# A change to a kernel

A Trainium2 kernel in raw Bass. Each change is traced through the code before it is run; then its result is given, and at the end why.

## The inputs

From the reference program:

~~~python
D_MODEL = 1024
BATCH = 1
SEQ = 512
DEPTH = 2
DEC_BATCH = 1
DEC_SEQ = 32
PAST_LEN = 1024
CHUNK = 64
HEAD_DIM = 64
A_HEADS = D_MODEL // 256
A_V_DIM = 2 * HEAD_DIM
A_WIDTH = A_HEADS * A_V_DIM
R_HEADS = D_MODEL // 256
R_KEY_DIM = HEAD_DIM
R_V_DIM = HEAD_DIM
R_WIDTH = R_HEADS * R_V_DIM
C_WIDTH = D_MODEL // 4
CONV_WIDTH = 31
MIX_WIDTH = A_WIDTH + R_WIDTH + C_WIDTH
_IN_COLS = [A_HEADS * 2 * HEAD_DIM, A_HEADS * 2 * HEAD_DIM, A_WIDTH,
            R_HEADS * R_KEY_DIM, R_HEADS * R_KEY_DIM, R_WIDTH, R_WIDTH, 2 * C_WIDTH]
IN_WIDTH = sum(_IN_COLS)
IN_SPLITS = [sum(_IN_COLS[:i + 1]) for i in range(len(_IN_COLS) - 1)]
N_BUCKETS = 32
MAX_DISTANCE = 128
Q_BLOCK = 128
ROPE_BASE = 10000.0
N_EXPERTS = 16
N_GROUPS = 4
EXPERTS_PER_GROUP = N_EXPERTS // N_GROUPS
TOP_K = 2
D_EXPERT = 512
PLE_DIM = 256
ALPHA = (2 * DEPTH) ** 0.25
BETA = (8 * DEPTH) ** -0.25
LN_EPS = 1e-5
NEG_INF = -1e30
kernel_name = "hybrid_streaming_encoder_step"
~~~

The reference program's inputs, by name, type and shape:

~~~text
x_prompt: float32 [1, 512, 1024]
x_sample: float32 [1, 32, 1024]
p_prompt: float32 [2, 1, 512, 256]
p_sample: float32 [2, 1, 32, 256]
cache_k: float32 [2, 1, 1024, 4, 128]
cache_v: float32 [2, 1, 1024, 4, 128]
state_ret: float32 [2, 1, 4, 64, 64]
state_conv: float32 [2, 1, 30, 256]
ln_emb_g: float32 [1024]
ln_emb_b: float32 [1024]
rel_bias: float32 [32, 4]
w_router: float32 [1024, 16]
b_router: float32 [16]
w_in: float32 [2, 1024, 3072]
lam_q1: float32 [2, 64]
lam_k1: float32 [2, 64]
lam_q2: float32 [2, 64]
lam_k2: float32 [2, 64]
subln_g: float32 [2, 128]
dw_w: float32 [2, 31, 256]
dw_b: float32 [2, 256]
conv_ln_g: float32 [2, 256]
conv_ln_b: float32 [2, 256]
w_out: float32 [2, 1024, 1024]
ln1_g: float32 [2, 1024]
ln1_b: float32 [2, 1024]
w_exp_gate: float32 [2, 16, 1024, 512]
w_exp_up: float32 [2, 16, 1024, 512]
w_exp_down: float32 [2, 16, 512, 1024]
ln2_g: float32 [2, 1024]
ln2_b: float32 [2, 1024]
w_ple_gate: float32 [2, 1024, 1024]
b_ple_gate: float32 [2, 1024]
w_ple_proj: float32 [2, 256, 1024]
~~~

## The kernel

This version passes the check below. Parts that the changes do not touch are left out, as marked.

~~~python
from contextlib import ExitStack
import numpy as np
import concourse.bass as bass
from concourse import mybir
F32 = mybir.dt.float32
I32 = mybir.dt.int32
ALU = mybir.AluOpType
ACT = mybir.ActivationFunctionType
X = mybir.AxisListType.X
P = 128
D = 1024
DEPTH = 2
SEQ, DEC = 512, 32
TOK = SEQ + DEC
TILES = 5
PAST = 1024
NKEY = PAST + DEC
H = 4
HD = 64
VD = 128
CW = 31
CH = 256
NE = 16
FF = 512
PLE = 256
KC = D // P
ALPHA = (2 * DEPTH) ** 0.25
EPS = 1e-5
NEG = -1e30
CHUNK = 64
MAXBLK = (2 * TOK - NE) // P + NE
MINBLK = -(-2 * TOK // P)
UPAD = (CW - 1) + SEQ + (CW - 1) + DEC
UOUT = UPAD - (CW - 1)
USAMP = SEQ + CW - 1
SLOTS = 6
REL0 = PAST + DEC - 1
NREL = 1184
GROUPS = (2, 5, 0, 1, 3, 4)
PIECES = [(g, t, half) for g in (3, 4) for t in range(TILES) for half in range(2)]
ATT_STEPS = 4 * 4 + 3
def pieces(u):
    return PIECES[u:] if u == ATT_STEPS - 1 else PIECES[u:u + 1]
ROWS = [P] * 4 + [DEC]
def span(t):
    return slice(t * P, t * P + ROWS[t])
FEATURE_BLOCKS = {5: (2, 0, 3, 1), 0: (0, 1, 2, 3), 1: (0, 1, 2, 3)}
HALF = TOK // 2
EARLY_PP = 2
# ... lines 50 to 81 left out
    for n, key in enumerate(keys + late, 7):
# ... lines 83 to 86 left out
WHERE, BANK_USES = bank_plan()
UNITS = [("in", g, k) for g in GROUPS for k in range(2)]
UNITS += [("ck", 0), ("ck", 1), ("cv", 0), ("cv", 1)]
UNITS += [("wo", n, k) for n in range(2) for k in range(2)]
BEFORE_BLOCKS = len(UNITS)
UNITS += [("pg", n, k) for n in range(2) for k in range(2)]
UNIT_AT = {u: (n % SLOTS, n // SLOTS) for n, u in enumerate(UNITS)}
SLOT_USES = len(UNITS) // SLOTS
assert len(UNITS) % SLOTS == 0
BLOCK_UNITS = [("gate", 0), ("gate", 1), ("up", 0), ("up", 1), ("down", 0), ("down", 1)]
BLOCK_SLOT = {u: (BEFORE_BLOCKS + n) % SLOTS for n, u in enumerate(BLOCK_UNITS)}
ROOTS = ["conv"] + [("att", i) for i in range(4)] + ["ret", "samp"]
ROOTS += [("ln1", t) for t in range(TILES)] + [("ln2", t) for t in range(TILES)]
ROOT_AT = {k: n for n, k in enumerate(ROOTS)}
TURNS = [(rows, t) for rows in ("conv", "ret") for t in range(TILES)]
UNITS_ATT = [(i, h) for i in range(4) for h in range(H)]
# ... lines 103 to 143 left out
def encoder_step(nc, a, o, c):
    ctx = ExitStack()
    with ctx:
        def sb(name, shape, dt=F32):
            return ctx.enter_context(nc.sbuf_tensor(name, list(shape), dt))
        def sem(name):
            return ctx.enter_context(nc.semaphore(name))
        psum = ctx.enter_context(nc.psum_tensor("psum", [P, 8, 512], F32))
# ... lines 152 to 154 left out
        xT = sb("xT", [P, KC, TOK])
        bias_p = sb("bias_p", [P, H, 512])
        bias_s = sb("bias_s", [P, NKEY])
        region = sb("region", [P, 23730])
        def part(at, *shape):
            n = int(np.prod(shape))
            ap = region[:, at:at + n]
            if len(shape) == 2:
                ap = ap.rearrange("p (a b) -> p a b", a=shape[0])
            elif len(shape) == 3:
                ap = ap.rearrange("p (a b c) -> p a b c", a=shape[0], b=shape[1])
            return ap, at + n
# ... lines 167 to 188 left out
        c_tok, at = part(at, TILES, CH)
# ... lines 190 to 206 left out
        xe, at = part(at, D)
        xeT, at = part(at, KC, P)
        sg, at = part(at, 512)
        hb, at = part(at, 512)
        hT, at = part(at, 4, P)
        ye, at = part(at, D)
        lgT = region[0:NE, at + 16 * 80:at + 16 * 80 + TOK]
        rt, at = part(at, 24, 80)
        assert at <= 23730, at
        at = 2 * D
        b_rows, at = part(at, 3, 512)
        b_rev, at = part(at, H, 512)
        bs_rev, at = part(at, NKEY)
        flip, at = part(at, 2, P)
        boh, at = part(at, NREL)
        relb, at = part(at, H)
        assert at <= zero_at
        zero, _ = part(zero_at, D)
        ident = sb("ident", [P, P])
        before = sb("before", [P, P])
        ones = sb("ones", [P, P])
# ... lines 228 to 246 left out
        st = sb("st", [P, 2, 6])
        mv = sb("mv", [P, TILES, 2])
# ... lines 249 to 258 left out
        XG = nc.dram_tensor("expert_rows", (MAXBLK * P, D), F32)
        BS = nc.dram_tensor("bias_rows", (H, NREL), F32)
# ... lines 261 to 263 left out
        free = [sem(f"bank_free{i}") for i in range(8)]
# ... lines 265 to 290 left out
        sig_done = sem("sig_done")
        u_done = sem("u_done")
        conv_done = sem("conv_done")
        rot_done = sem("rot_done")
        rkd_done = sem("rkd_done")
        r_done = sem("ret_state_done")
        rg_done = sem("ret_gate_done")
        inner_done = sem("inner_done")
        ret_done = sem("ret_done")
        cln_done = sem("conv_norm_done")
        conv_act = sem("conv_act")
        lam_ask = sem("lam_ask")
        lam_got = sem("lam_got")
        g_full = {3: sem("rot_input_full"), 4: sem("ret_value_full")}
        g_used = {3: sem("rot_input_used"), 4: sem("ret_value_used")}
        s_full = sem("score_full")
        s_used = sem("score_used")
        s_max = sem("score_max")
        p_exp = sem("prob_exp")
# ... lines 310 to 338 left out
        assigned = sem("assigned")
# ... lines 340 to 364 left out
        def use(key):
            return WHERE[key][0]
        def B(key):
            return bank[WHERE[key][0]]
        def taken(l, key):
            b, n = WHERE[key]
            return l * BANK_USES[b] + n
        def slot(u):
            s = UNIT_AT[u][0] if u in UNIT_AT else BLOCK_SLOT[u]
            return ring[:, s, :, :]
        def loads(l, u):
            return l * SLOT_USES + UNIT_AT[u][1]
        def root_no(l, key):
            return TILES + l * len(ROOTS) + ROOT_AT[key]
        block = ctx.enter_context(nc.Block())
        @block.sync
        def _(sp_):
            e = sp_
            def hold(signal, count):
                e.wait_ge(signal, count)
                e.sem_inc(sp_pass, 1)
# ... lines 386 to 409 left out
            def one(ap):
                return ap.rearrange("p l c n -> p (l c) n")
# ... lines 412 to 425 left out
            with e.Fori(0, DEPTH) as l:
                L = bass.ds(l, 1)
# ... lines 428 to 508 left out
                def part_of(name, k, le):
                    for n in range(2):
                        u = (name, n)
                        s = BLOCK_SLOT[u]
                        src = {"gate": wg, "up": wu, "down": wd}[name]
                        done = {"gate": gate_full, "up": up_full, "down": dn_full[n]}[name]
                        hold(done, base + k + 1)
                        e.dma_start(ring[:, s, :, :], one(src[:, le, n, :, :])).then_inc(b_full[s], 16)
                def rows_of(k, src):
                    hold(xe_turned, base + k + 1)
                    e.dma_start(xe, src).then_inc(xe_full, 16)
                def expert(k):
                    return bass.ds(l * NE + e.value_load(ctl[0:1, bass.ds(k + 2, 1)], min_val=0, max_val=NE - 1), 1)
# ... lines 522 to 552 left out
            def root(number, cols):
                pl.wait_ge(root_ask, number + 1)
                pl.tensor_tensor(rr[:, 0:cols], rq[:, 0:cols], half[:, 0:cols], ALU.pow).then_inc(root_got, 1)
# ... lines 556 to 593 left out
        def rows_out(pe, l, i):
            pe.wait_ge(o_done, 4 * l + i + 1 + 1)
            for h in range(H):
                m = pe.transpose(bank[6 + i % 2][:, h * P:(h + 1) * P], o_tok[:, i % 2, h * P:(h + 1) * P], ident[:])
            m.then_inc(oT_full, 1)
        @block.tensor
        def _(pe):
            def room(l, key):
                b = use(key)
                pe.wait_ge(free[b], taken(l, key) + 1)
            def turned(l, key):
                pe.wait_ge(free[use(key)], taken(l, key) + 1 + 1)
            def turn_tile(l, name, ready, t):
                pe.wait_ge(ready, TILES * l + t + 1)
                for s in range(2):
                    key = (name, t, s)
                    room(l, key)
                    if t == 4:
                        pe.sem_inc(pe_pass, 1)
                    for q in range(4):
                        m = pe.transpose(B(key)[:, q * ROWS[t]:(q + 1) * ROWS[t]],
                                         x[0:ROWS[t], t, (4 * s + q) * P:(4 * s + q + 1) * P],
                                         ident[0:ROWS[t], 0:ROWS[t]])
                    m.then_inc(full[use(key)], 1)
# ... lines 618 to 625 left out
            for n in range(3):
                w = min(512, NKEY - 512 * n)
                pe.matmul(bank[4 + n][:, 0:w], flip[:, 1, :], bs_rev[:, 512 * n:512 * n + w], start=True, stop=True).then_inc(bias_ps, 1)
            pe.wait_ge(bias_done, 7)
            pe.wait_ge(consts_in, 16 * 9)
            with pe.Fori(0, DEPTH) as l:
# ... lines 632 to 679 left out
                    for s in range(2):
                        m = pe.transpose(B(key)[0:ROWS[t], s * P:(s + 1) * P], cT[:, s, c0:c0 + ROWS[t]], ident[:])
                    m.then_inc(full[use(key)], 1)
                room(l, ("tail",))
                for n, end in enumerate((CW - 1 + SEQ, UPAD)):
                    for s in range(2):
                        m = pe.transpose(B(("tail",))[0:CW - 1, (2 * n + s) * P:(2 * n + s + 1) * P], uT[:, s, end - (CW - 1):end], ident[:])
                m.then_inc(full[use(("tail",))], 1)
                turned(l, ("tail",))
                turned(l, ("ktok", 4))
                n_att = len(UNITS_ATT)
                for u in range(ATT_STEPS):
                    if u < n_att:
                        i, h = UNITS_ATT[u]
                        if u >= 1:
                            pe.wait_ge(s_used, n_att * l + u)
                        nk = (i + 1) * P
                        for m2 in range(2):
                            r = slice(HD * m2, HD * m2 + HD)
# ... lines 699 to 830 left out
                def logits(t):
                    for s in range(2):
                        turned(l, ("x1", t, s))
                    key = ("logT", t)
                    room(l, key)
                    pe.sem_inc(pe_pass, 1)
                    for kc in range(KC):
                        m = pe.matmul(B(key)[0:NE, 0:ROWS[t]], w_rt[:, kc, :], xT[:, kc, span(t)], start=kc == 0, stop=kc == KC - 1)
                    m.then_inc(full[use(key)], 1)
                def product(t, n):
                    key = ("wo", t, n)
                    room(l, key)
                    for kc in range(KC):
                        u = ("wo", n, kc // 4)
                        if t == 0 and kc % 4 == 0:
                            pe.wait_ge(w_full[UNIT_AT[u][0]], 16 * (loads(l, u) + 1))
                        m = pe.matmul(B(key)[0:ROWS[t], :], mixT[kc][:, span(t)], slot(u)[:, kc % 4, :], start=kc == 0, stop=kc == KC - 1)
                    m.then_inc(full[use(key)], 1)
# ... lines 849 to 902 left out
                def project(t):
                    turned(l, ("pT", t))
                    for n in range(2):
                        key = ("pp", t, n)
                        room(l, key)
                        for s in range(2):
                            m = pe.matmul(B(key)[0:ROWS[t], :], pleT[:, s, span(t)], wp[:, s, n * 512:(n + 1) * 512], start=s == 0, stop=s == 1)
                        m.then_inc(full[use(key)], 1)
                for t in range(EARLY_PP):
                    project(t)
                pe.wait_ge(assigned, l + 1)
                key = ("rank",)
                room(l, key)
                for t in range(TILES):
                    for j in range(t + 1):
                        m = pe.matmul(B(key)[:, NE * t:NE * t + NE], ones[:] if j < t else before[:], rt[:, 0, NE * j:NE * j + NE], start=j == 0, stop=j == t)
                for j in range(TILES):
                    m = pe.matmul(B(key)[:, NE * TILES:NE * TILES + NE], ones[:], rt[:, 0, NE * j:NE * j + NE], start=j == 0, stop=j == TILES - 1)
                m.then_inc(full[use(key)], 1)
                for t in range(EARLY_PP, TILES):
                    project(t)
                turned(l, ("rank",))
                turned(l, ("pp", 4, 1))
                pe.wait_ge(routed, l + 1)
                pe.sem_inc(pe_pass, 1)
                base = pe.value_load(ctl[0:1, 0:1], min_val=0, max_val=MAXBLK * (DEPTH - 1))
                mid = pe.value_load(ctl[0:1, 1:2], min_val=MINBLK - 2, max_val=MAXBLK - 2)
                def turn_rows(k):
                    pe.wait_ge(xe_full, 16 * (base + k + 1))
                    for q in range(KC):
                        m = pe.transpose(bank[q // 4][:, (q % 4) * P:(q % 4 + 1) * P], xe[:, q * P:(q + 1) * P], ident[:])
                    m.then_inc(xe_turned, 1)
                def into_expert(k, name, b, used, done):
                    pe.wait_ge(used, base + k + 1)
                    for kc in range(KC):
                        s = BLOCK_SLOT[(name, kc // 4)]
                        if kc % 4 == 0:
                            pe.wait_ge(b_full[s], 16 * (base + k + 1))
                        m = pe.matmul(bank[b][:, :], xeT[:, kc, :], ring[:, s, kc % 4, :], start=kc == 0, stop=kc == KC - 1)
                    m.then_inc(done, 1)
                def gate(k):
                    pe.wait_ge(xeT_done, 2 * (base + k + 1))
                    into_expert(k, "gate", 2, silu_done, gate_full)
                def up(k):
                    into_expert(k, "up", 3, h_done, up_full)
                def turn_hidden(k):
                    pe.wait_ge(h_done, base + k + 1 + 1)
                    for q in range(4):
                        m = pe.transpose(bank[4 + 3 * (q // 2)][:, (q % 2) * P:(q % 2 + 1) * P], hb[:, q * P:(q + 1) * P], ident[:])
                    m.then_inc(hT_full, 1)
                def down(k):
                    pe.wait_ge(hT_done, 2 * (base + k + 1))
                    pe.wait_ge(ye_done, 2 * (base + k) + 1)
                    for n in range(2):
                        s = BLOCK_SLOT[("down", n)]
                        pe.wait_ge(b_full[s], 16 * (base + k + 1))
                        for q in range(4):
                            m = pe.matmul(bank[5 + n][:, :], hT[:, q, :], ring[:, s, q, :], start=q == 0, stop=q == 3)
                        m.then_inc(dn_full[n], 1)
# ... lines 962 to 978 left out
                turn_tile(l, "x2", x2_ready, 0)
# ... lines 980 to 992 left out
                            turn_tile(l, "x2", x2_ready, t + 1)
# ... lines 994 to 996 left out
        def values(sc, l, i):
            sc.wait_ge(pv_full, len(UNITS_ATT) * l + 4 * i + 4)
            if i >= 2:
                sc.wait_ge(oT_full, 4 * l + i - 1)
            sc.wait_ge(o_done, 4 * l + i + 1)
            for h in range(H):
                c = slice(h * VD, (h + 1) * VD)
                sc.activation(o_tok[:, i % 2, c], bank[6 + i % 2][:, c], ACT.Square, accum_out=sq4[:, h:h + 1])
            sc.drain()
            sc.activation(o_tok[:, i % 2, :], bank[6 + i % 2][:, :], ACT.Copy).then_inc(sq_done, 1)
        def gates(sc, l, t):
            for n in range(2):
                sc.wait_ge(pg_sum, 2 * (TILES * l + t) + n + 1)
                sc.activation(xe[0:ROWS[t], n * 512:(n + 1) * 512], xe[0:ROWS[t], n * 512:(n + 1) * 512], ACT.Sigmoid).then_inc(pg_sig, 1)
        @block.scalar
        def _(sc):
            def filled(l, key):
                sc.wait_ge(full[use(key)], taken(l, key) + 1)
            def take(l, key, dst, src, func=ACT.Copy):
                filled(l, key)
                sc.activation(dst, src, func).then_inc(free[use(key)], 1)
            def quad(ap, r):
                return ap[:, 0:4 * r].rearrange("p (q r) -> p q r", q=4)
            for dst, src in ((boh[0:32], c["bucket"]), (relb[0:32], a["rel_bias"]), (flip, c["flip"])):
# ... lines 1021 to 1029 left out
            for n in range(3):
                w = min(512, NREL - 512 * n)
                sc.wait_ge(bias_ps, n + 1)
                sc.activation(b_rows[0:H, n, 0:w], bank[n][0:H, 0:w], ACT.Copy).then_inc(bias_row, 1)
            for h in range(H):
                sc.wait_ge(bias_ps, 4 + h)
                sc.activation(bias_p[:, h, :], bank[h][:, :], ACT.Copy).then_inc(bias_done, 1)
            for n in range(3):
                w = min(512, NKEY - 512 * n)
                sc.wait_ge(bias_ps, 8 + n)
                sc.activation(bias_s[:, 512 * n:512 * n + w], bank[4 + n][:, 0:w], ACT.Copy).then_inc(bias_done, 1)
            with sc.Fori(0, DEPTH) as l:
                def values_out(t):
                    key = ("in", 2, t)
                    take(l, key, v_tok[0:ROWS[t], t, :], B(key)[0:ROWS[t], :])
# ... lines 1045 to 1056 left out
                sc.wait_ge(lam_ask, l + 1)
                sc.activation(lam[:, 2:4], lam[:, 0:2], ACT.Exp).then_inc(lam_got, 1)
                for b in range(4):
                    for half in range(2):
                        key = ("in", 0, b, half)
                        take(l, key, qT[:, b, half * HALF:(half + 1) * HALF], B(key)[:, 0:HALF])
                for t in range(TILES):
                    key = ("ktok", t)
                    take(l, key, k_tok[0:ROWS[t], t, :], B(key)[0:ROWS[t], :])
                n_att = len(UNITS_ATT)
                def rows_in(i):
                    sc.wait_ge(oT_full, 4 * l + i + 1)
                    sc.activation(qT[:, :, span(i)], quad(bank[6 + i % 2], P), ACT.Copy).then_inc(oT_done, 1)
                for u in range(ATT_STEPS):
                    if u < n_att:
                        nk = (UNITS_ATT[u][0] + 1) * P
                        sc.wait_ge(s_max, n_att * l + u + 1)
                        for m2 in range(2):
                            m = sc.activation(pbuf[:, u % 3, m2, 0:nk], pbuf[:, u % 3, m2, 0:nk], ACT.Exp,
                                              bias=nmax[:, u % 3, m2:m2 + 1], accum_out=psm[:, u % 3, m2:m2 + 1])
                        m.then_inc(p_exp, 1)
                    for g, t, half in pieces(u):
# ... lines 1079 to 1082 left out
                        sc.wait_ge(g_full[4], TILES * l + t + 1)
                        sc.activation(rvg[0:ROWS[t], t, :], bank[3][0:ROWS[t], :], ACT.Copy).then_inc(g_used[4], 1)
                    if 2 <= u < n_att + 2:
                        w = u - 2
                        nk = (UNITS_ATT[w][0] + 1) * P
                        sc.wait_ge(pT_full, n_att * l + w + 1)
                        sc.activation(pT[:, w % 2, 0:nk], bank[4 + w % 2][:, 0:nk], ACT.Copy).then_inc(pT_done, 1)
                    if u >= 7 and (u - 7) % 4 == 0:
                        values(sc, l, (u - 7) // 4)
# ... lines 1092 to 1102 left out
                sc.activation(rvg[:, 0:4, CH:512], rvg[:, 0:4, CH:512], ACT.Silu)
                sc.activation(rvg[0:DEC, 4, CH:512], rvg[0:DEC, 4, CH:512], ACT.Silu).then_inc(rg_done, 1)
                for h in range(H):
                    for n in range(2):
                        sc.wait_ge(ck_full[n], H * l + h + 1)
                        sc.activation(kcT[:, h % 2, n * 512:(n + 1) * 512], bank[5 + n][:, :], ACT.Copy).then_inc(ck_done[n], 1)
                for n, (rows, t) in enumerate(TURNS):
                    r, f = ROWS[t], 4 if rows == "ret" else 6
                    sc.wait_ge(mt_full, len(TURNS) * l + n + 1)
                    sc.activation(xT[:, f:f + 2, span(t)], bank[5 + n % 2][:, 0:2 * r].rearrange("p (s r) -> p s r", s=2), ACT.Copy).then_inc(mt_done, 1)
                sc.wait_ge(ss_max, l + 1)
                for m2 in range(2):
                    m = sc.activation(sp[:, m2, :], sp[:, m2, :], ACT.Exp, bias=nmax[:, 0, m2:m2 + 1], accum_out=psm[:, 0, m2:m2 + 1])
                m.then_inc(ss_exp, 1)
                sc.wait_ge(sT_full, 3 * l + 1)
                sc.activation(spT[:, 0:4, :], quad(bank[0], P), ACT.Copy).then_inc(sT_done, 1)
                sc.wait_ge(sT_full, 3 * l + 3)
                sc.activation(spT[0:DEC, 8, :], bank[2][0:DEC, 0:P], ACT.Copy).then_inc(sT_done, 1)
                sc.wait_ge(soT_full, l + 1)
                sc.activation(qT[:, :, SEQ:TOK], quad(bank[4], DEC), ACT.Copy).then_inc(soT_done, 1)
                for t in range(TILES):
                    for s in range(2):
# ... lines 1125 to 1128 left out
                sc.wait_ge(rt_max, l + 1)
                sc.activation(rt[:, 3, :], rt[:, 1, :], ACT.Exp).then_inc(rt_exp, 1)
                for t in range(TILES):
                    key = ("pT", t)
# ... lines 1133 to 1141 left out
                mid = sc.value_load(ctl[0:1, 1:2], min_val=MINBLK - 2, max_val=MAXBLK - 2)
                def rows_half(k, first=False):
                    sc.wait_ge(xe_turned, base + k + 1 + 1)
                    if not first:
                        sc.wait_ge(up_full, base + k + 1)
                    sc.activation(xeT[:, 0:4, :], quad(bank[0], P), ACT.Copy).then_inc(xeT_done, 1)
                def silu(k):
                    sc.wait_ge(gate_full, base + k + 1 + 1)
                    sc.wait_ge(h_done, base + k + 1)
                    sc.activation(sg, bank[2][:, :], ACT.Silu).then_inc(silu_done, 1)
                def hidden_half(k):
                    sc.wait_ge(hT_full, base + k + 1)
                    sc.activation(hT[:, 0:2, :], bank[4][:, 0:2 * P].rearrange("p (q r) -> p q r", q=2), ACT.Copy).then_inc(hT_done, 1)
                def result(k, dst):
                    sc.wait_ge(dn_full[0], base + k + 1 + 1)
                    sc.wait_ge(y_out, 16 * (base + k) + 1)
                    sc.activation(ye[:, 0:512], bank[5][:, :], ACT.Copy).then_inc(ye_done, 1)
                    sc.wait_ge(ye_done, 2 * (base + k + 1) + 1)
                    sc.dma_start(dst, ye).then_inc(y_out, 16)
# ... lines 1161 to 1165 left out
                with sc.Fori(0, mid) as k:
                    rows_half(k + 2)
                    result(k, ygd[bass.ds(k * P, P), :])
                    hidden_half(k + 1)
                    silu(k + 2)
                result(mid, ygd[bass.ds((mid) * P, P), :])
                hidden_half(mid + 1)
                result(mid + 1, ygd[bass.ds((mid + 1) * P, P), :])
                for t in range(TILES):
                    key = ("x2", t, 0)
                    take(l, key, xT[:, 0:4, span(t)], quad(B(key), ROWS[t]))
                    if t > 0:
                        gates(sc, l, t - 1)
                gates(sc, l, TILES - 1)
        @block.vector
        def _(ve):
            asked = []
            def filled(l, key):
                ve.wait_ge(full[use(key)], taken(l, key) + 1)
            def quad(ap, r):
                return ap[:, 0:4 * r].rearrange("p (q r) -> p q r", q=4)
            def root_of(number, src, cols, scale=None, after=None):
                ve.drain()
                if after is not None:
                    ve.wait_ge(*after)
                if scale is None:
                    ve.tensor_scalar(rq[:, 0:cols], src, EPS, None, ALU.add).then_inc(root_ask, 1)
                else:
                    ve.tensor_scalar(rq[:, 0:cols], src, scale, EPS, ALU.mult, ALU.add).then_inc(root_ask, 1)
                ve.wait_ge(root_got, number + 1)
            def norm(number, t, ready, lnp=lnp):
                r = ROWS[t]
                ve.drain()
                for n in range(2):
                    ve.bn_stats(st[0:r, n, :], x[0:r, t, n * 512:(n + 1) * 512])
                ve.drain()
                ve.bn_aggr(mv[0:r, t, :], st[0:r, :, :].rearrange("p a b -> p (a b)"))
                ve.drain()
                ve.tensor_scalar(rq[0:r, 0:1], mv[0:r, t, 1:2], EPS, None, ALU.add).then_inc(root_ask, 1)
                ve.wait_ge(root_got, number + 1)
                ve.scalar_tensor_tensor(x[0:r, t, :], x[0:r, t, :], mv[0:r, t, 0:1], lnp[0:r, 0, :], ALU.subtract, ALU.mult)
                ve.drain()
                ve.scalar_tensor_tensor(x[0:r, t, :], x[0:r, t, :], rr[0:r, 0:1], lnp[0:r, 1, :], ALU.mult, ALU.add).then_inc(ready, 1)
# ... lines 1209 to 1219 left out
            with ve.Fori(0, DEPTH) as l:
                n_att = len(UNITS_ATT)
                def free_after(m, key):
                    m.then_inc(free[use(key)], 1)
                key = ("hw",)
                filled(l, key)
                ve.tensor_copy(hwT[:], B(key)[:, 0:2 * HD].rearrange("p (s r) -> p s r", s=2)).then_inc(free[use(key)], 1)
                ve.drain()
                ve.memset(uT[:, :, 0:CW - 1], 0.0)
                ve.tensor_copy(uT[:, :, USAMP:USAMP + CW - 1], hwT[:, :, 0:CW - 1])
                for s in range(2):
                    for half in range(2):
# ... lines 1232 to 1237 left out
                        if prompt < HALF:
                            m = ve.tensor_tensor(uT[:, s, UPAD - DEC:UPAD], B(key)[:, prompt:HALF], cT[:, s, SEQ:TOK], ALU.mult)
                        m.then_inc(free[use(key)], 1)
                        ve.sem_inc(free[use(("in", 5, 2 + s, half))], 1)
                taps = [(j, s) for j in range(CW) for s in range(2)]
                def convolve(n):
                    for _ in range(min(n, len(taps))):
                        j, s = taps.pop(0)
                        if s == 0:
                            ve.drain()
                        src = uT[:, s, j:j + UOUT]
                        if j == 0:
                            m = ve.tensor_scalar(cT[:, s, :], src, hwT[:, s, 32:33], hwT[:, s, HD - 1:HD], ALU.mult, ALU.add)
                        else:
                            m = ve.scalar_tensor_tensor(cT[:, s, :], src, hwT[:, s, 32 + j:33 + j], cT[:, s, :], ALU.mult, ALU.add)
                        if not taps:
                            m.then_inc(conv_done, 1)
# ... lines 1255 to 1263 left out
                ve.tensor_tensor(lam[:, 0:1], lam[:, 3:4], lam[:, 2:3], ALU.subtract)
                ve.drain()
                ve.tensor_tensor(lam[:, 0:1], lam[:, 0:1], lam0[:, 0:1], ALU.subtract)
                convolve(len(taps))
                for b in range(4):
                    for half in range(2):
                        key = ("in", 1, b, half)
                        filled(l, key)
                        ve.tensor_copy(kT[:, b, half * HALF:(half + 1) * HALF], B(key)[:, 0:HALF]).then_inc(free[use(key)], 1)
                for t in range(TILES):
                    key = ("convT", t)
                    r = ROWS[t]
                    filled(l, key)
                    ve.tensor_copy(c_tok[0:r, t, :], B(key)[0:r, 0:CH])
                    ve.bn_stats(st[0:r, t % 2, :], B(key)[0:r, 0:CH]).then_inc(free[use(key)], 1)
                    ve.drain()
                    ve.bn_aggr(mv[0:r, t, :], st[0:r, t % 2, :])
                key = ("tail",)
                ve.wait_ge(out_c, 32 * l + 1)
                filled(l, key)
                ve.tensor_copy(tails[:].rearrange("p a b -> p (a b)"), B(key)[0:CW - 1, :]).then_inc(free[use(key)], 1)
                ve.drain()
                ve.sem_inc(tail_done, 1)
                rtmp = region[:, conv_at + 1280:conv_at + 1792]
                def rotate(t):
                    r = ROWS[t]
# ... lines 1290 to 1302 left out
                    ve.tensor_tensor(ov[:, :, 1, :], ov[:, :, 1, :], tb, ALU.add).then_inc(rot_done, 1)
                    ve.drain()
                    kd = rdec[0:r, 1 if t < 4 else 2, :].unsqueeze(2).to_broadcast([r, H, HD])
                    m = ve.tensor_tensor(rkd[0:r, t, :].rearrange("p (h d) -> p h d", h=H),
                                         rqk[0:r, t, CH:512].rearrange("p (h d) -> p h d", h=H), kd, ALU.mult)
                    if t == TILES - 1:
                        m.then_inc(rkd_done, 1)
                def conv_norm(step):
                    if step == 1:
                        root_of(root_no(l, "conv"), mv[:, :, 1], TILES)
                        ve.tensor_copy(crr[:], rr[:, 0:TILES])
                    for t in range(TILES):
                        r = ROWS[t]
                        if step == 1:
                            ve.scalar_tensor_tensor(c_tok[0:r, t, :], c_tok[0:r, t, :], mv[0:r, t, 0:1], clnp[0:r, 0, :], ALU.subtract, ALU.mult)
                        else:
                            ve.scalar_tensor_tensor(c_tok[0:r, t, :], c_tok[0:r, t, :], crr[0:r, t:t + 1], clnp[0:r, 1, :], ALU.mult, ALU.add).then_inc(cln_done, 1)
                def combine(w):
                    nk = (UNITS_ATT[w][0] + 1) * P
                    ve.wait_ge(p_exp, n_att * l + w + 1)
                    ve.reciprocal(pw[:, w % 3, :], psm[:, w % 3, :])
                    ve.drain()
                    ve.tensor_tensor(pw[:, w % 3, 1:2], pw[:, w % 3, 1:2], lam[:, 0:1], ALU.mult)
                    ve.tensor_scalar(pbuf[:, w % 3, 0, 0:nk], pbuf[:, w % 3, 0, 0:nk], pw[:, w % 3, 0:1], None, ALU.mult)
                    ve.drain()
                    ve.scalar_tensor_tensor(pbuf[:, w % 3, 0, 0:nk], pbuf[:, w % 3, 1, 0:nk], pw[:, w % 3, 1:2], pbuf[:, w % 3, 0, 0:nk], ALU.mult, ALU.add).then_inc(p_done, 1)
                def norm_rows(i):
                    root_of(root_no(l, ("att", i)), sq4[:], 4, 1.0 / VD, (sq_done, 4 * l + i + 1))
                    ov = o_tok[:, i % 2, :].rearrange("p (h d) -> p h d", h=H)
                    ve.tensor_tensor(ov, ov, rr[:, 0:4].unsqueeze(2).to_broadcast([P, H, VD]), ALU.mult)
                    ve.drain()
                    ve.tensor_tensor(ov, ov, subg[:].unsqueeze(1).to_broadcast([P, H, VD]), ALU.mult).then_inc(o_done, 1)
                ve.wait_ge(xg_zeroed, 16 * MAXBLK)
                for u in range(n_att + 1):
                    if u < n_att:
# ... lines 1338 to 1342 left out
                        ve.drain()
                        ve.tensor_reduce(nmax[:, u % 3, :], pbuf[:, u % 3, :, 0:nk], X, ALU.max, negate=True).then_inc(s_max, 1)
                    if u >= 1:
                        combine(u - 1)
# ... lines 1347 to 1355 left out
                for t in range(4):
# ... lines 1357 to 1359 left out
                    if t == 3:
                        m.then_inc(free[use(("kv", 0))], 1)
                    ve.drain()
                filled(l, ("kv", 1))
                for q in range(2):
                    m = ve.scalar_tensor_tensor(rst[:, 6, q, :], rst[:, 5, q, :], rdec[:, 3, 2 + q:3 + q], B(("kv", 1))[:, HD * q:HD * q + HD], ALU.mult, ALU.add)
                m.then_inc(free[use(("kv", 1))], 1)
                ve.drain()
                ve.sem_inc(r_done, 1)
                for t in range(TILES):
                    for b in range(2):
# ... lines 1371 to 1373 left out
                        ve.tensor_tensor(inner[0:r, t, 2 * b:2 * b + 2, 0:r], B(key)[0:r, 0:2 * P].rearrange("p (q i) -> p q i", q=2)[:, :, 0:r],
                                         decay[0:r, b, :, 0:r], ALU.mult).then_inc(free[use(key)], 1)
                    ve.drain()
                    ve.sem_inc(inner_done, 1)
# ... lines 1378 to 1406 left out
                ve.drain()
                ve.tensor_reduce(nmax[:, 0, :], sp, X, ALU.max, negate=True).then_inc(ss_max, 1)
                ve.wait_ge(ss_exp, l + 1)
                ve.reciprocal(pw[:, 0, :], psm[:, 0, :])
# ... lines 1411 to 1415 left out
                ve.wait_ge(sT_full, 3 * l + 2)
                ve.tensor_copy(spT[:, 4:8, :], quad(bank[1], P)).then_inc(sT_done, 1)
                ve.wait_ge(so_full, l + 1)
                ve.tensor_copy(so[:, 0, :], bank[3][:, 0:VD])
# ... lines 1420 to 1426 left out
                for t in range(TILES):
                    r = ROWS[t]
                    for n in range(2):
                        key = ("wo", t, n)
                        filled(l, key)
                        xs = x[0:r, t, n * 512:(n + 1) * 512]
                        ve.scalar_tensor_tensor(xs, xs, ALPHA, B(key)[0:r, :], ALU.mult, ALU.add).then_inc(free[use(key)], 1)
                    norm(root_no(l, ("ln1", t)), t, x1_ready)
                ve.wait_ge(ple_in, 16 * 6 * (l + 1))
                def R(i, a=0, b=80):
                    return rt[:, i, a:b]
                def by(ap, n):
                    return ap.rearrange("p (g e) -> p g e", e=n)
                def over(ap, n):
                    return ap.unsqueeze(2).to_broadcast([ap.shape[0], ap.shape[1], n])
                def tt(out, p, q, op):
                    m = ve.tensor_tensor(out, p, q, op)
                    ve.drain()
                    return m
                def red(out, p, op):
                    ve.tensor_reduce(out, p, X, op)
                    ve.drain()
                def one_hot(values, best, cand, top, out, n):
                    tt(by(cand, 4), by(values, 4), over(best, 4), ALU.is_equal)
                    tt(by(cand, 4), by(cand, 4), first[:].unsqueeze(1).to_broadcast([P, n, 4]), ALU.mult)
                    red(top, by(cand, 4), ALU.max)
                    tt(by(out, 4), by(cand, 4), over(top, 4), ALU.is_equal)
                ve.memset(R(1, 64, 80), 0.0)
                ve.drain()
                key = ("logit",)
                filled(l, key)
                ve.tensor_tensor(by(R(1, 0, 64), NE), by(B(key)[:, 0:64], NE), b_rt[:].unsqueeze(1).to_broadcast([P, 4, NE]), ALU.add)
                ve.tensor_tensor(rt[0:DEC, 1, 64:80], B(key)[0:DEC, 64:80], b_rt[0:DEC, :], ALU.add).then_inc(free[use(key)], 1)
                ve.drain()
                red(R(2, 0, 5), by(R(1), NE), ALU.max)
                ve.tensor_tensor(by(R(1), NE), by(R(1), NE), over(R(2, 0, 5), NE), ALU.subtract).then_inc(rt_max, 1)
                ve.wait_ge(rt_exp, l + 1)
                red(R(2, 5, 10), by(R(3), NE), ALU.add)
                ve.reciprocal(R(2, 10, 15), R(2, 5, 10))
                ve.drain()
                tt(by(R(4), NE), by(R(3), NE), over(R(2, 10, 15), NE), ALU.mult)
                red(R(5, 0, 20), by(R(4), 4), ALU.max)
                one_hot(R(4), R(5, 0, 20), R(6), R(5, 20, 40), R(7), 20)
                ve.scalar_tensor_tensor(R(8), R(7), -4.0, R(4), ALU.mult, ALU.add)
                ve.drain()
                red(R(5, 40, 60), by(R(8), 4), ALU.max)
                one_hot(R(8), R(5, 40, 60), R(9), R(5, 60, 80), R(10), 20)
                tt(R(11, 0, 20), R(5, 0, 20), R(5, 40, 60), ALU.add)
                red(R(12, 0, 5), by(R(11, 0, 20), 4), ALU.max)
                one_hot(R(11, 0, 20), R(12, 0, 5), R(11, 20, 40), R(12, 5, 10), R(13, 0, 20), 5)
                tt(by(R(13, 20, 40), 4), by(R(13, 0, 20), 4), over(valid[:], 4), ALU.mult)
                tt(by(R(14), 4), by(R(7), 4), over(R(13, 20, 40), 4), ALU.mult)
                tt(by(R(15), 4), by(R(10), 4), over(R(13, 20, 40), 4), ALU.mult)
                ve.tensor_tensor(R(0), R(14), R(15), ALU.add).then_inc(assigned, 1)
                ve.tensor_tensor(R(16, 0, 20), R(5, 0, 20), R(13, 0, 20), ALU.mult)
                tt(R(16, 20, 40), R(5, 40, 60), R(13, 0, 20), ALU.mult)
                red(R(12, 10, 20), by(R(16, 0, 40), 4), ALU.add)
                tt(R(12, 20, 25), R(12, 10, 15), R(12, 15, 20), ALU.add)
                ve.reciprocal(R(12, 25, 30), R(12, 20, 25))
                ve.drain()
                for n in range(2):
                    ve.tensor_tensor(gsel[:, n, :], R(12, 10 + 5 * n, 15 + 5 * n), R(12, 25, 30), ALU.mult)
                key = ("rank",)
                filled(l, key)
                ve.tensor_copy(R(17), B(key)[:, 0:80])
                ve.tensor_copy(R(18, 0, 16), B(key)[:, 80:96]).then_inc(free[use(key)], 1)
                ve.drain()
                ve.tensor_scalar(R(18, 16, 32), R(18, 0, 16), 0.0, None, ALU.is_gt)
# ... lines 1495 to 1519 left out
                mid = ve.value_load(ctl[0:1, 1:2], min_val=MINBLK - 2, max_val=MAXBLK - 2)
                def rows_half(k, first=False):
                    ve.wait_ge(xe_turned, base + k + 1 + 1)
                    if not first:
                        ve.wait_ge(up_full, base + k + 1)
                    ve.tensor_copy(xeT[:, 4:8, :], quad(bank[1], P)).then_inc(xeT_done, 1)
                def hidden(k):
                    ve.wait_ge(silu_done, base + k + 1 + 1)
                    ve.wait_ge(up_full, base + k + 1 + 1)
                    ve.tensor_tensor(hb, sg, bank[3][:, :], ALU.mult).then_inc(h_done, 1)
                def hidden_half(k):
                    ve.wait_ge(hT_full, base + k + 1)
                    ve.tensor_copy(hT[:, 2:4, :], bank[7][:, 0:2 * P].rearrange("p (q r) -> p q r", q=2)).then_inc(hT_done, 1)
                def result(k):
                    ve.wait_ge(dn_full[1], base + k + 1 + 1)
                    ve.wait_ge(y_out, 16 * (base + k) + 1)
                    ve.tensor_copy(ye[:, 512:1024], bank[6][:, :]).then_inc(ye_done, 1)
# ... lines 1537 to 1552 left out
                def gate_add(t):
                    r = ROWS[t]
                    ve.drain()
                    for n in range(2):
                        key = ("pg", t, n)
                        c = slice(n * 512, (n + 1) * 512)
                        filled(l, key)
                        ve.tensor_tensor(xe[0:r, c], B(key)[0:r, :], bple[0:r, c], ALU.add)
                        ve.drain()
                        ve.sem_inc(pg_sum, 1)
                        ve.sem_inc(free[use(key)], 1)
                    for n in range(2):
                        c = slice(n * 512, (n + 1) * 512)
                        ve.wait_ge(pg_sig, 2 * (TILES * l + t) + n + 1)
                        ve.tensor_tensor(xe[0:r, c], xe[0:r, c], plp[0:r, t, c], ALU.mult)
                    ve.drain()
                    ve.tensor_tensor(x[0:r, t, :], x[0:r, t, :], xe[0:r, :], ALU.add).then_inc(x_ready, 1)
                ve.wait_ge(ln2p_in, 32 * (l + 1))
                for t in range(TILES):
                    r = ROWS[t]
                    b = t % 2
                    ve.wait_ge(yg_full[b], 32 * (l * (3 - b) + t // 2 + 1))
                    for n in range(2):
                        m = ve.scalar_tensor_tensor(x[0:r, t, :], yg[0:r, b, n, :], gsel[0:r, n, t:t + 1], x[0:r, t, :], ALU.mult, ALU.add)
                        if n == 0:
                            ve.drain()
                    m.then_inc(yg_used, 1)
                    norm(root_no(l, ("ln2", t)), t, x2_ready)
                    key = ("x2", t, 1)
                    filled(l, key)
                    ve.tensor_copy(xT[:, 4:8, span(t)], quad(B(key), r)).then_inc(free[use(key)], 1)
                    if t > 0:
                        gate_add(t - 1)
                gate_add(TILES - 1)
_INS = ["x_prompt", "x_sample", "p_prompt", "p_sample", "cache_k", "cache_v", "state_ret", "state_conv",
        "ln_emb_g", "ln_emb_b", "rel_bias", "w_router", "b_router", "w_in", "lam_q1", "lam_k1", "lam_q2", "lam_k2",
        "subln_g", "dw_w", "dw_b", "conv_ln_g", "conv_ln_b", "w_out", "ln1_g", "ln1_b",
        "w_exp_gate", "w_exp_up", "w_exp_down", "ln2_g", "ln2_b", "w_ple_gate", "b_ple_gate", "w_ple_proj"]
_OUTS = [("y_prompt", (1, SEQ, D)), ("y_sample", (1, DEC, D)),
         ("new_k_prompt", (DEPTH, 1, SEQ, H, 2 * HD)), ("new_v_prompt", (DEPTH, 1, SEQ, H, VD)),
# ... lines 1593 to 1595 left out
def kernel(**inputs):
# ... lines 1597 to 1602 left out
    for name in _INS:
        v = _np.ascontiguousarray(inputs[name])
        arrays[f"in_{name}_dram"] = v
        ins[name] = nc.dram_tensor(f"in_{name}_dram", v.shape, _mybir.dt.from_np(v.dtype), kind="ExternalInput").ap()
    for name, v in constants().items():
        v = _np.ascontiguousarray(v)
        arrays[f"const_{name}_dram"] = v
        consts[name] = nc.dram_tensor(f"const_{name}_dram", v.shape, _mybir.dt.from_np(v.dtype), kind="ExternalInput").ap()
    for name, shape in _OUTS:
        outs[name] = nc.dram_tensor(f"out_{name}_dram", shape, _mybir.dt.float32, kind="ExternalOutput").ap()
# ... lines 1613 to 1616 left out
~~~

## The check

Each version is built for the chip and then run in the instruction-level simulator with its race detector on. The run must end, and the outputs must be finite and agree with the reference within bounds. A version can fail by a data race, a semaphore race, a deadlock, NaN or inf, wrong values, a read of memory that it has not written, or a refusal by the build. The simulator fills memory that was never written with NaN and refuses most reads of bytes that still belong to an earlier tile.

## Change 1, to the kernel above

~~~diff
--- before.py
+++ after.py
@@ -213,6 +213,7 @@
         lgT = region[0:NE, at + 16 * 80:at + 16 * 80 + TOK]
         rt, at = part(at, 24, 80)
         assert at <= 23730, at
+        before_tile = rt[:, 19:21, :].rearrange("p a b -> p (a b)")[:, 0:NE * (TILES + 1)]
         at = 2 * D
         b_rows, at = part(at, 3, 512)
         b_rev, at = part(at, H, 512)
@@ -297,6 +298,7 @@
         rg_done = sem("ret_gate_done")
         inner_done = sem("inner_done")
         ret_done = sem("ret_done")
+        c_copied = sem("conv_copied")
         cln_done = sem("conv_norm_done")
         conv_act = sem("conv_act")
         lam_ask = sem("lam_ask")
@@ -686,7 +688,7 @@
                         m = pe.transpose(B(("tail",))[0:CW - 1, (2 * n + s) * P:(2 * n + s + 1) * P], uT[:, s, end - (CW - 1):end], ident[:])
                 m.then_inc(full[use(("tail",))], 1)
                 turned(l, ("tail",))
-                turned(l, ("ktok", 4))
+                turned(l, ("convT", 4))
                 n_att = len(UNITS_ATT)
                 for u in range(ATT_STEPS):
                     if u < n_att:
@@ -913,11 +915,10 @@
                 pe.wait_ge(assigned, l + 1)
                 key = ("rank",)
                 room(l, key)
-                for t in range(TILES):
-                    for j in range(t + 1):
-                        m = pe.matmul(B(key)[:, NE * t:NE * t + NE], ones[:] if j < t else before[:], rt[:, 0, NE * j:NE * j + NE], start=j == 0, stop=j == t)
-                for j in range(TILES):
-                    m = pe.matmul(B(key)[:, NE * TILES:NE * TILES + NE], ones[:], rt[:, 0, NE * j:NE * j + NE], start=j == 0, stop=j == TILES - 1)
+                n = NE * TILES
+                pe.matmul(B(key)[:, 0:n], before[:], rt[:, 0, :], start=True, stop=False)
+                pe.matmul(B(key)[:, 0:n], ones[:], before_tile[:, 0:n], start=False, stop=True)
+                m = pe.matmul(B(key)[:, n:n + NE], ones[:], before_tile[:, n:n + NE], start=True, stop=True)
                 m.then_inc(full[use(key)], 1)
                 for t in range(EARLY_PP, TILES):
                     project(t)
@@ -1063,6 +1064,12 @@
                 for t in range(TILES):
                     key = ("ktok", t)
                     take(l, key, k_tok[0:ROWS[t], t, :], B(key)[0:ROWS[t], :])
+                for t in range(TILES):
+                    key = ("convT", t)
+                    filled(l, key)
+                    sc.activation(c_tok[0:ROWS[t], t, :], B(key)[0:ROWS[t], 0:CH], ACT.Copy).then_inc(free[use(key)], 1)
+                    sc.drain()
+                    sc.sem_inc(c_copied, 1)
                 n_att = len(UNITS_ATT)
                 def rows_in(i):
                     sc.wait_ge(oT_full, 4 * l + i + 1)
@@ -1172,8 +1179,9 @@
                 hidden_half(mid + 1)
                 result(mid + 1, ygd[bass.ds((mid + 1) * P, P), :])
                 for t in range(TILES):
-                    key = ("x2", t, 0)
-                    take(l, key, xT[:, 0:4, span(t)], quad(B(key), ROWS[t]))
+                    for s in range(2):
+                        key = ("x2", t, s)
+                        take(l, key, xT[:, 4 * s:4 * s + 4, span(t)], quad(B(key), ROWS[t]))
                     if t > 0:
                         gates(sc, l, t - 1)
                 gates(sc, l, TILES - 1)
@@ -1270,14 +1278,6 @@
                         key = ("in", 1, b, half)
                         filled(l, key)
                         ve.tensor_copy(kT[:, b, half * HALF:(half + 1) * HALF], B(key)[:, 0:HALF]).then_inc(free[use(key)], 1)
-                for t in range(TILES):
-                    key = ("convT", t)
-                    r = ROWS[t]
-                    filled(l, key)
-                    ve.tensor_copy(c_tok[0:r, t, :], B(key)[0:r, 0:CH])
-                    ve.bn_stats(st[0:r, t % 2, :], B(key)[0:r, 0:CH]).then_inc(free[use(key)], 1)
-                    ve.drain()
-                    ve.bn_aggr(mv[0:r, t, :], st[0:r, t % 2, :])
                 key = ("tail",)
                 ve.wait_ge(out_c, 32 * l + 1)
                 filled(l, key)
@@ -1309,6 +1309,12 @@
                         m.then_inc(rkd_done, 1)
                 def conv_norm(step):
                     if step == 1:
+                        for t in range(TILES):
+                            r = ROWS[t]
+                            ve.wait_ge(c_copied, TILES * l + t + 1)
+                            ve.bn_stats(st[0:r, t % 2, :], c_tok[0:r, t, :])
+                            ve.drain()
+                            ve.bn_aggr(mv[0:r, t, :], st[0:r, t % 2, :])
                         root_of(root_no(l, "conv"), mv[:, :, 1], TILES)
                         ve.tensor_copy(crr[:], rr[:, 0:TILES])
                     for t in range(TILES):
@@ -1452,6 +1458,7 @@
                     red(top, by(cand, 4), ALU.max)
                     tt(by(out, 4), by(cand, 4), over(top, 4), ALU.is_equal)
                 ve.memset(R(1, 64, 80), 0.0)
+                ve.memset(before_tile[:, 0:NE], 0.0)
                 ve.drain()
                 key = ("logit",)
                 filled(l, key)
@@ -1477,7 +1484,12 @@
                 tt(by(R(13, 20, 40), 4), by(R(13, 0, 20), 4), over(valid[:], 4), ALU.mult)
                 tt(by(R(14), 4), by(R(7), 4), over(R(13, 20, 40), 4), ALU.mult)
                 tt(by(R(15), 4), by(R(10), 4), over(R(13, 20, 40), 4), ALU.mult)
-                ve.tensor_tensor(R(0), R(14), R(15), ALU.add).then_inc(assigned, 1)
+                tt(R(0), R(14), R(15), ALU.add)
+                for t in range(TILES):
+                    m = ve.tensor_tensor(before_tile[:, NE * (t + 1):NE * (t + 2)], before_tile[:, NE * t:NE * (t + 1)], R(0, NE * t, NE * (t + 1)), ALU.add)
+                    if t < TILES - 1:
+                        ve.drain()
+                m.then_inc(assigned, 1)
                 ve.tensor_tensor(R(16, 0, 20), R(5, 0, 20), R(13, 0, 20), ALU.mult)
                 tt(R(16, 20, 40), R(5, 40, 60), R(13, 0, 20), ALU.mult)
                 red(R(12, 10, 20), by(R(16, 0, 40), 4), ALU.add)
@@ -1578,9 +1590,6 @@
                             ve.drain()
                     m.then_inc(yg_used, 1)
                     norm(root_no(l, ("ln2", t)), t, x2_ready)
-                    key = ("x2", t, 1)
-                    filled(l, key)
-                    ve.tensor_copy(xT[:, 4:8, span(t)], quad(B(key), r)).then_inc(free[use(key)], 1)
                     if t > 0:
                         gate_add(t - 1)
                 gate_add(TILES - 1)
~~~

### Trace

1. The hunks in order.
- The region layout gains `before_tile`, a view of 96 columns over `rt` rows 19 and 20.
- A semaphore `c_copied` is added.
- PE waits on `turned(l, ("convT", 4))` in place of `("ktok", 4)`.
- The rank product becomes three matmuls: `rt[:, 0, :]` by `before`, then two with `before_tile`, into bank columns 0:80 and 80:96.
- The scalar engine copies `convT` to `c_tok`, drains, and increments `c_copied`.
- The scalar engine takes both halves of `x2`.
- The vector engine loses its `convT` loop, and `conv_norm(1)` gains the statistics, read from `c_tok`.
- `ve.memset(before_tile[:, 0:NE], 0.0)` is added next to the memset of `R(1, 64, 80)`.
- Prefix sums fill `before_tile`, and `assigned` moves to the last of them.
- The vector copy of `("x2", t, 1)` goes.

2. convT hand-off. Does `c_copied` cover the copy? In layer 0 the scalar engine increments it to 1..5 after a drain each time, and the vector engine waits for `TILES * l + t + 1` = 1, 3 and 5 at t = 0, 2 and 4. In layer 1 the waits are 6..10. Only the scalar engine increments it. The drain stands before `sc.sem_inc(c_copied, 1)`, so the data is in `c_tok`. `free[...]` still gets one increment per convT key. The in-place write of `c_tok` follows `root_of`, which begins with `ve.drain()`. `st[0:r, t % 2, :]` at t = 2 reuses half 0 after the drain of t = 1, which follows the `bn_aggr` of t = 0. That part is ordered.

3. The removed convT loop held only `filled` waits. The PE wait changed from ktok 4 to convT 4. The scalar engine issues the ktok copies before convT, and its queue is strict FIFO; `sc.drain()` after convT 0 also precedes the convT 4 copy, so ktok 4 is complete too. The `kT` copies on the vector engine still precede the `tail` copy, which PE waits for. No cycle appears, since `convT` needs only `conv_done` and free banks, and `convolve(len(taps))` ends before any of the moved waits.

4. Rank arithmetic. With block 0 zero, block t + 1 = block t + R(0) block t, so block t is the sum of tiles j < t. For t = 2 that is tiles 0 and 1, as the old `ones` matmuls summed. Block 5 is the total over all five, at columns 80:96. The 96 columns lie inside rows 19 and 20 (160 columns). The first matmul starts the group over columns 0:80, the second adds, and the third starts on disjoint columns. Its start clears bits over the bank, but nothing adds to 0:80 afterwards, and the Trainium skill's PSUM page says that data is kept. Every prefix step has a drain between it and the next, and `tt(R(0), ...)` drains as well. `assigned` rides on the last one. The values are right if the bytes of `before_tile` are private.

5. Who else uses those bytes? The lines directly above the new name are:
`lgT = region[0:NE, at + 16 * 80:at + 16 * 80 + TOK]`
`rt, at = part(at, 24, 80)`
With A the start of `rt`, `lgT` is A+1280 to A+1824 on partitions 0..15, which is `rt` rows 16 to 22. `before_tile` is A+1520 to A+1616 on all partitions. Its columns 0:16 are A+1520..A+1536, so `lgT` columns 240..255, which are logits of tile 1 (128..255) on partitions 0..15. The overlap is real. The question is whether `lgT` is dead at the first write.

6. Life of `lgT`. PE's `logits(t)` forms `B(key)[0:NE, 0:ROWS[t]]`, experts on partitions. The vector engine reads `("logit",)` as `B(key)[:, 0:64]`, tokens on partitions. Between the two, a copy to SBUF and a transpose are needed, and `lgT` of width TOK fits that purpose. The exact copy and transpose lines are left out. The completion that tells the vector engine that `lgT` has been read is `filled(l, ("logit",))`. In the passing code every printed write to rows 16 and up (`R(16...)`, `R(17)`, `R(18...)`) comes after that wait. The only write before it is `R(1, 64, 80)`, at A+144..A+160, outside `lgT`.

7. The new memset against that wait. The order on the vector engine is:
`ve.memset(R(1, 64, 80), 0.0)`
`ve.memset(before_tile[:, 0:NE], 0.0)`
`ve.drain()`
`filled(l, key)` with key `("logit",)`.
Does an earlier vector wait order it? Before it stand `filled` on `("wo", 4, 0)` and `("wo", 4, 1)`, `root_got` inside `norm(..., 4, x1_ready)`, and `ple_in`. The wo waits cover PE work issued before `product(4)`. Tile 4's logits need `x1_ready` from the same `norm(4)`, through `turned(l, ("x1", 4, s))`, so the scalar copy of tile 4 and the one completion on `("logit",)` come after `norm(4)`. `root_got` comes from the Pool engine, and `ple_in` belongs to loads. Neither speaks for PE's reading of `lgT`.

8. Could tile 1's transpose have finished before `product(4)`? That would need the omitted PE lines to interleave transposes of `lgT` with the wo products. The `logit` bank is signalled once, after all tiles, and a batch of transposes at the end is the natural reading. In that reading the vector memset goes out right after `norm(4)`, while PE still turns tile 4, multiplies its logits and waits for the scalar copy. Nothing orders the write of `lgT[0:16, 240:256]` with PE's later read. If the write wins, tokens 240..255 get zero logits, with wrong routing as a second effect.

9. The later prefix writes to A+1536..A+1616 come after `filled(logit)`, so those are ordered. Between rank and the next layer the omitted router lines may reuse rows 19 and 20; they follow `filled(("rank",))`, which follows the matmuls.

10. x2 move. The scalar engine takes (x2, t, 0) and then (x2, t, 1), both turned by `turn_tile` before any `pg` product of t. Increments per key stay at one. `gate_add(t-1)` writes `x` of tile t-1 only after `filled(("pg", t-1, n))`, which follows the transposes. `gates(t-1)` waits on `pg_sum` from the vector engine, which no longer waits on x2. No cycle and no race appear.

11. Weighing. The convT, rank and x2 changes close. The memset of `before_tile` writes bytes of `lgT` ahead of the only printed wait that ends its life, and no printed wait orders it with PE's read. The race detector would report this regardless of which side wins, ahead of any comparison of values. The remaining doubt is the omitted order of the `lgT` transposes. The forecast is a data race.

Verdict before the run: it fails with a data race (chance of passing: 8 in 100).

### Result

The version failed with a data race.

~~~text
RaceCondition: Single-core race (core 0)
READ(region) without proper synchronization with prior op WRITE(region) which is DVE instruction #398, but this READ is only synchronized with DVE instructions through #396.
Prior Instruction I-4610 : DVE Memset out=[dt.float32@region_set+22832:[[23730, 128], [1, 16]]] mode=Const constant=0 
Current Instruction I-2420 :  PE Matmult out=[dt.float32@psum_set+3088:[[4096, 128], [1, 16]]] in=[dt.float32@ident_set:[[128, 16], [1, 16]], dt.float32@region_set+22720:[[23730, 16], [1, 128]]] start_tensor_calc=True stop_tensor_calc=True is_transpose=True tile_size=(32, 128) tile_position=(0, 0) 
~~~

## Trying a fix

Steps 7 and 8 found this fault: the DVE Memset at region+22832, 16 wide, meets PE's transpose read of 128 columns from 22720 on 16 partitions, tile 1 of `lgT`. PE is synchronized only through #396, not #398. Moving the memset behind `filled(l, key)` for `("logit",)` orders it.

~~~diff
--- before.py
+++ after.py
@@ -1459,8 +1459,8 @@
                     tt(by(out, 4), by(cand, 4), over(top, 4), ALU.is_equal)
                 ve.memset(R(1, 64, 80), 0.0)
-                ve.memset(before_tile[:, 0:NE], 0.0)
                 ve.drain()
                 key = ("logit",)
                 filled(l, key)
+                ve.memset(before_tile[:, 0:NE], 0.0)
                 ve.tensor_tensor(by(R(1, 0, 64), NE), by(B(key)[:, 0:64], NE), b_rt[:].unsqueeze(1).to_broadcast([P, 4, NE]), ALU.add)
                 ve.tensor_tensor(rt[0:DEC, 1, 64:80], B(key)[0:DEC, 64:80], b_rt[0:DEC, :], ALU.add).then_inc(free[use(key)], 1)
~~~

The memset now follows the wait on the completed logit transposes, so it is ordered after PE's read of `lgT`. Later drains stand before the first prefix sum reads block 0, and `assigned` still covers all six blocks. No semaphore count or space total changes. The remaining risk is a second fault hidden by the first, in the moved `convT` or `x2` work or in omitted uses of rows 19 and 20; the printed waits speak against one. Chance of passing: 87 in 100.

The patched version passed the check.

The pass confirms that the memset behind the `("logit",)` wait is ordered with PE's read; the patched version was not run on a chip. The patch cures the fault: one existing wait now covers the write, no order beyond that is added, and all of the change is kept. It gives up only the chance to zero block 0 before the logits arrive.

## Why change 1 failed

A write to reused bytes must be ordered after their last reader. The rule comes from the alias in the code and from the message; the Trainium skill's big-picture page adds that engines run in parallel and that unsynced access to the same memory is a real hazard. Before the change, the printed vector writes through `rt` to the rows under `lgT` all came after `filled` on `("logit",)`. A run on a chip could give wrong values: a memset landing between the copy and the transpose would zero those logits (not run).

The trace in hindsight. The forecast was right. Steps 5 and 7 decided it and hold: the overlap of `before_tile` with `lgT`, and the memset ahead of `filled` on `("logit",)`. Step 6 inferred the copy and transpose of `lgT` from left-out lines; the message confirms a PE transpose that reads those bytes. Step 8 guessed that the transposes come at the end. The message settles that they are not ordered after the memset, though not where they stand among PE's other work. Parts of steps 3, 9 and 10 also rested on left-out lines; the patched version keeps those changes, and the check found no fault in them.

To carry over. When a change places a new buffer over rows of an existing scratch area, compute its offsets against every other view of that area. Then check, for each view that overlaps, that the new buffer's first write, even a zero fill, is ordered after the last read of the old contents, and that the next write through the old view is ordered after the new buffer's last read.
